# A change to a kernel

A Trainium2 kernel in raw Bass. Each change is traced through the code before it is run; then its result is given, and at the end why.

## The inputs

From the reference program:

~~~python
D_MODEL = 1024
BATCH = 1
SEQ = 512
DEPTH = 1
ROPE_THETA = 500000.0
EPS = 1e-6
Q_BLOCK = 128
NEG = -1e30
MLA_HEADS = 8
MLA_NOPE = 64
MLA_ROPE = 32
MLA_QK = MLA_NOPE + MLA_ROPE
MLA_V = 64
MLA_Q_LORA = 768
MLA_KV_LORA = 256
NSA_HEADS = 8
NSA_KV_GROUPS = 2
NSA_REP = NSA_HEADS // NSA_KV_GROUPS
NSA_HEAD = 64
NSA_ROT = NSA_HEAD // 4
CMP_LEN = 32
CMP_STRIDE = 16
CMP_HIDDEN = 256
SEL_LEN = 64
SEL_TOP = 8
SEL_Q_BLOCK = 64
WINDOW = 256
N_NSA_BRANCH = 3
FORCE_BONUS = 1e4
KV_W = NSA_KV_GROUPS * NSA_HEAD
N_BRANCH = 2
D_FF = -(-8 * D_MODEL // (3 * 256)) * 256
N_MOD = 6
IN_SIZES = (MLA_Q_LORA, MLA_KV_LORA, MLA_ROPE, NSA_HEADS * NSA_HEAD,
            KV_W, KV_W, KV_W, KV_W, KV_W, KV_W,
            NSA_HEADS * N_NSA_BRANCH, D_MODEL, D_MODEL)
D_IN = sum(IN_SIZES)
DEPTH_2 = 2
HEAD_DIM = 64
N_HEADS = D_MODEL // HEAD_DIM
N_HEADS_A = N_HEADS // 4
N_HEADS_B = N_HEADS // 4
N_HEADS_C = N_HEADS - N_HEADS_A - N_HEADS_B
WIDTH_A = N_HEADS_A * HEAD_DIM
def setup_inputs(seed=0):
    out = dict(first_inputs(seed))
    for name, value in second_inputs(seed + 1).items():
        if name != "x":
            out[name + "_2"] = value
    return out
def setup_inputs(seed=0):
    import zlib
    import numpy as np
    out = dict(_drawn_inputs(seed))
    spreads = {}
    factors = {'norm1_gain': 8.0,
     'mla_q_a_gain': 8.0,
     'mla_kv_a_gain': 8.0,
     'mla_q_gain': 8.0,
     'mla_k_gain': 8.0,
     'nsa_q_gain': 8.0,
     'nsa_kc_gain': 8.0,
     'nsa_ks_gain': 8.0,
     'nsa_kw_gain': 8.0,
     'cmp_pos_k': 8.0,
     'cmp_w1_k': 3.048,
     'cmp_w2_k': 3.172,
     'cmp_pos_v': 4.097,
     'norm2_gain': 7.092,
     'g_mix_2': 2.992,
     'lambda_k1_2': 4.108,
     'lambda_q2_2': 2.84,
     'g_diff_2': 42.848,
     'g_ffn_2': 7.945,
     'conv_b_2': 15.498,
     'g_final_2': 22.924}
    for name, (base, spread) in spreads.items():
        noise = np.random.default_rng([zlib.crc32(name.encode()), seed]).standard_normal(out[name].shape)
        drawn = base * np.exp(spread * noise) if base else spread * noise
        out[name] = __import__('jax').numpy.asarray(drawn.astype(out[name].dtype))
    for name, factor in factors.items():
        out[name] = (out[name] * factor).astype(out[name].dtype)
    return out
~~~

## The kernel

This version passes the check below. Parts that the changes do not touch are left out, as marked.

~~~python
import math
from contextlib import ExitStack
import numpy as np
import concourse.bass as bass
from concourse import mybir
D_MODEL, SEQ = 1024, 512
P = 128
KD = D_MODEL // P
TT = SEQ // P
LAYERS = 2
MLA_HEADS, MLA_NOPE, MLA_ROPE, MLA_V = 8, 64, 32, 64
MLA_QK = MLA_NOPE + MLA_ROPE
Q_LORA, KV_LORA = 768, 256
HEADS, GROUPS, HD = 8, 2, 64
REP = HEADS // GROUPS
# ... lines 16 to 21 left out
D_FF = 2816
FB = D_FF // P
SLAB, PIECE = 2048, 512
EPS = 1e-6
NEG = 1e30
N_MOD = 6
TAIL = 312
TAIL_VW, TAIL_G, TAIL_PE = 128, 256, 280
THETA = 500000.0
LAM_INIT = [0.8 - 0.6 * math.exp(-0.3 * layer) for layer in range(LAYERS)]
DIFF = 32
N_IN, N_TAIL, N_QB, N_KVB, N_GATE, N_OM, N_ON, N_WOUT = 8, 2, 3, 1, 8, 2, 2, 4
N_UP, N_DOWN, N_IN2 = D_FF // 128, FB // 2, 12
PER_LAYER = N_IN2 + N_WOUT + N_UP + N_DOWN
# ... lines 36 to 41 stand in the diff
                  ("conv_w", LAYERS * 3 * 2 * FB), ("conv_b", LAYERS * 2 * FB)):
    COLS[_name] = sum(n for _, n in COLS.values()), _n
NCOL = sum(n for _, n in COLS.values())
ROWS = {}
for _name, _n in (("mla_q", MLA_QK), ("mla_k", MLA_QK), ("q", HD), ("kc", HD), ("ks", HD), ("kw", HD),
                  ("diff", LAYERS * HD), ("lq1", LAYERS * DIFF), ("lk1", LAYERS * DIFF),
# ... lines 48 to 61 left out
def build(nc, xT_d, slabs_d, ada_d, c_d, cols_d, rows_d, consts_d, strips_d, pos_d, cpos_d,
# ... lines 63 to 65 left out
    ds = bass.ds
    ctx = ExitStack()
    with ctx:
        def sb(name, shape, dt=f32):
            return ctx.enter_context(nc.sbuf_tensor(name, shape, dt))
        def sem(name):
            return ctx.enter_context(nc.semaphore(name))
        xT = sb("xT", [P, KD, SEQ])
        raw = sb("raw", [P, 2, SLAB])
        w_hi = sb("w_hi", [P, 2, SLAB], f32r)
        w_lo = sb("w_lo", [P, 2, SLAB], f32r)
        aux = sb("aux", [P, 2, D_MODEL])
        cols = sb("cols", [P, NCOL])
# ... lines 79 to 81 left out
        mod = sb("mod", [P, N_ADA])
# ... lines 83 to 93 left out
        def at(name, offset, shape, dt=f32):
            n = 4 * int(np.prod(shape[1:]))
            assert offset + n <= arena_size, (name, offset + n)
            return nc.alloc_sbuf_tensor_at(name, shape, dt, offset=arena_at + offset)
# ... lines 98 to 149 left out
        ada_last = at("ada_last", 0, [P, 2, D_MODEL])
# ... lines 151 to 161 left out
        t3 = at("t3", 49152, [P, KD + 1, SEQ])
        f_hi = at("f_hi", 0, [P, KD, SEQ], f32r)
        f_lo = at("f_lo", 16384, [P, KD, SEQ], f32r)
        a_hi = at("a_hi", 32768, [P, FB, SEQ], f32r)
        a_lo = at("a_lo", 77824, [P, FB, SEQ], f32r)
        u_hi = at("u_hi", 86016, [P, KD, SEQ], f32r)
# ... lines 168 to 173 stand in the diff
        T2a = at("T2a", 57344, [P, 8, SEQ])
        T2b = aux[:].rearrange("p a (b s) -> p (a b) s", s=SEQ)
        ring_2 = at("ring_2", 81920, [P, 9, SEQ])
# ... lines 177 to 187 left out
        PS = ctx.enter_context(nc.psum_tensor("PS", [P, 8, 512], f32))
# ... lines 189 to 200 left out
        def col(name, i=0, n=1):
            a = COLS[name][0]
            return cols[:, a + i:a + i + n]
# ... lines 204 to 220 left out
        slab_loaded = [sem("slab_loaded0"), sem("slab_loaded1")]
        hi_done, slab_split, slab_used = sem("hi_done"), sem("slab_split"), sem("slab_used")
# ... lines 223 to 228 left out
        part_ready, part_hi, part_low = sem("part_ready"), sem("part_hi"), sem("part_low")
# ... lines 230 to 232 left out
        up_drained, up_first = sem("up_drained"), sem("up_first")
        silu_ready, prod_ready, act_hi_ready = sem("silu_ready"), sem("prod_ready"), sem("act_hi_ready")
        gain_hi, gain_low = sem("gain_hi"), sem("gain_low")
        tok_sum, tok_root, tok_inv = sem("tok_sum"), sem("tok_root"), sem("tok_inv")
        conv_started, conv_ready = sem("conv_started"), sem("conv_ready")
# ... lines 238 to 260 left out
        early_hi, early_low, up_scaled = sem("early_hi"), sem("early_low"), sem("up_scaled")
        last_taken_act, last_taken_dve = sem("last_taken_act"), sem("last_taken_dve")
        turned = sem("turned")
        turned_act, turned_dve = sem("turned_act"), sem("turned_dve")
# ... lines 265 to 271 stand in the diff
            def load_first_ada(k):
                for u in (0, 1):
                    sp.dma_start(first_row(k, u), ada_d[KD * u + k]).then_inc(ada_first_loaded[k], 16)
            def load_slab(slot, n):
                src = slabs_d[n] if isinstance(n, int) else slabs_d[ds(n, 1)].rearrange("o p f -> (o p) f")
                sp.dma_start(raw[:, slot, :], src).then_inc(slab_loaded[slot], 16)
            def load_ada(slot, n, home):
                sp.dma_start(home[:, slot, :], ada_d[n]).then_inc(ada_loaded[slot], 16)
# ... lines 280 to 305 left out
            def some_ada(o, part, home, first=None, ks=range(KD)):
                for k in ks:
                    if o + k >= 2:
                        sp.wait_ge(ada_used, o + k - 1)
                    if first and k < 2:
                        sp.wait_ge(*first)
                    load_ada(k % 2, KD * part + k, home)
            for s in (0, 1):
                sp.wait_ge(slab_split, s + 1)
# ... lines 315 to 323 left out
            for q in range(6):
                sp.wait_ge(slab_split, gates2 + q - 1)
# ... lines 326 to 331 left out
            for i in range(4):
                some_ada(3 * KD, 5, ada_last, first=(slab_used, up0 + N_UP), ks=(2 * i, 2 * i + 1))
                if i < 3:
                    two_slabs(down0 + 2 + i)
            with sp.Fori(down0 + 5, N_SLABS // 2) as i:
# ... lines 337 to 343 stand in the diff
            sp.wait_ge(stored, 16 * KD // 2)
        @block.gpsimd
        def _(pool):
# ... lines 347 to 365 stand in the diff
                def low(j):
                    pool.wait_ge(piece_hi, 4 * n + j + 1)
                    nc.gpsimd.tensor_tensor(w_lo[:, n, cuts[j]], raw[:, n, cuts[j]], w_hi[:, n, cuts[j]].bitcast(f32),
                                            ALU.subtract).then_inc(piece_split, 1)
                for j in range(4):
                    nc.gpsimd.tensor_tensor(w_hi[:, n, cuts[j]], raw[:, n, cuts[j]], zero[:, 0:PIECE], ALU.add
# ... lines 372 to 374 left out
                pool.drain().then_inc(hi_done, 1)
                low(3)
                pool.drain().then_inc(slab_split, 1)
# ... lines 378 to 382 left out
            def rotate(x, tmp, n):
                half = MLA_ROPE // 2
                x1, x2 = x[:, :, :, 0:half], x[:, :, :, half:MLA_ROPE]
# ... lines 386 to 427 left out
            for n in range(N_IN, 2 * n_pieces):
                split(n % 2, n, n // 2, piece=PIECE,
                      size=4 * TAIL if n < N_IN + N_TAIL else 2 * Q_LORA if n < N_IN + N_TAIL + N_QB else SLAB)
# ... lines 431 to 433 left out
            def run(n0, n1):
# ... lines 435 to 440 left out
                if n1 % 2:
                    split(0, n1 - 1, n1 // 2)
            mlp0 = 2 * n_pieces + N_GATE + N_OM + N_ON + N_WOUT
            at = 2 * n_pieces + 2
            for n in [mlp0] + [mlp0 + N_UP + N_DOWN + layer * PER_LAYER + first for layer in range(LAYERS)
                               for first in (0, N_IN2 + N_WOUT)]:
                run(at, n)
# ... lines 448 to 453 stand in the diff
                self.meets = self.slab = self.drain = self.norms = self.bank = 0
                self.tile = self.value = self.map = self.pair = self.acopies = self.dcopies = 0
                self.turn = self.turn_a = self.turn_d = self.part = self.ffn = self.conv = 0
                self.x = self.free = self.pairs = self.roots = self.mixes = 0
# ... lines 458 to 469 left out
        M_SLOTS, P_SLOTS, PT_SLOTS, P_PAIRS = 2, 4, 3, 8
        FILL = (6, 1, 1, 1, 1)
        FILL_2 = (1, 1, 1, 1, 1, 1)
        class Plan:
            def __init__(self, jobs):
# ... lines 475 to 626 left out
        def _(pe):
# ... lines 628 to 633 left out
            def norm(t, residual=True, warm=16):
                ks = (3, 6, 7, 5) if residual else range(KD)
                for k in ks:
                    if residual and k < 6:
                        pe.wait_ge(pair_ready, at_.pairs + 1)
                        at_.pairs += 1
                    else:
                        pe.wait_ge(sq_ready, KD * at_.norms + k + 1)
                    last = nc.tensor.matmul(PS[:, 0, :], mean_w, t[:, k, :], start=not residual and k == 0,
                                            stop=k == ks[-1])
                last.then_inc(mean_ready, 1)
                at_.norms += 1
                for _ in range(warm):
                    nc.tensor.matmul(PS[:, 7 if residual else 3, 0:256], ident, causal[:, 0:256], start=True, stop=True)
# ... lines 648 to 654 left out
            def part_waits(n=KD):
                base = at_.part
                at_.part += n
                return lambda k: pe.wait_ge(part_low, base + k + 1)
# ... lines 659 to 745 left out
            def project(hi, lo, n, ready, bank_ready=None, after=None, by_bank=1, first=0):
                for s in range(first, n):
                    pe.wait_ge(slab_split, at_.slab + 1)
                    slab_features(at_.slab % 2, 2, 1024, lambda k: hi[:, 2 * s + k, :], lambda k: lo[:, 2 * s + k, :],
                                  lambda b: b, s == 0, s == n - 1, ready=lambda k: ready(2 * s + k),
                                  bank_ready=bank_ready if s == 0 else None, banks_signal=s == n - 1,
                                  order=range(KD) if s == n - 1 or s < by_bank - 1 else None,
                                  after=after if s == n - 1 else None)
                    at_.slab += 1
            def project_ffn(t, mean):
                def bank_ready(b):
                    if b in (2, 3):
                        pe.wait_ge(up_drained, at_.ffn - (3 - b))
                    else:
                        pe.wait_ge(act_low_ready, at_.ffn - (2 if b >= 4 else 1 - b))
                def one(slot, n, k0, start, stop):
                    pe.wait_ge(slab_split, n + 1)
                    def part(t, k):
                        kk = k0 + k
                        return (t[:, kk, :] if isinstance(kk, int)
                                else t[:, ds(kk, 1), :].rearrange("p o f -> p (o f)"))
                    slab_features(slot, 2, 1024, lambda k: part(a_hi, k), lambda k: part(a_lo, k),
                                  lambda b: b, start, stop, bank_ready=bank_ready if start else None,
                                  order=(4, 5, 6, 7, 2, 0, 3, 1) if start else range(KD) if stop else None,
                                  banks_signal=stop, after=mean_of_first(t) if stop and mean else None)
                base, par = at_.slab, at_.slab % 2
                pe.wait_ge(act_low_ready, at_.ffn - 2)
                one(par, base, 0, True, False)
                with pe.Fori(0, N_DOWN // 2 - 1) as i:
                    for s in (1, 2):
                        one((par + s) % 2, 2 * i + (base + s), 4 * i + 2 * s, False, False)
                for s in (N_DOWN - 2, N_DOWN - 1):
                    if s == N_DOWN - 1:
# ... lines 779 to 784 stand in the diff
                              lambda b: 2 * quarter + b, True, True, ready=ready, bank_ready=bank_ready,
                              order=(0, 1) if first_signal and not ready else None, first_signal=first_signal)
            def gates():
                ready, par = part_waits(), at_.slab % 2
# ... lines 789 to 796 left out
                at_.drain += N_GATE
            def early_pair(base, layer):
# ... lines 799 to 803 left out
                feature_slab_fill(base % 2, 0, base, u_hi, u_lo,
                                  lambda k: pe.wait_ge(early_low, KD * layer + k + 1), up_first, bank_free_of)
# ... lines 806 to 808 left out
            def ffn_up(early=None):
                base, par, drained = at_.slab, at_.slab % 2, at_.ffn
                ready = part_waits()
# ... lines 812 to 1109 left out
            project(m_hi, m_lo, N_WOUT, part_waits(),
                    lambda b: pe.wait_ge(bank_free, at_.free + 8 + b + 1), mean_of_first(t3), by_bank=2)
            at_.free += 16
            def mlp(t, mean=False, early=None):
# ... lines 1114 to 1121 stand in the diff
                a0, d0 = at_.turn_a, at_.turn_d
                drained5 = at_.drain + 5
                def two_turned(n):
# ... lines 1125 to 1150 left out
                m0, base, act0 = at_.map, at_.turn_d, at_.turn_a
# ... lines 1152 to 1195 left out
        def _(act):
# ... lines 1197 to 1199 left out
            def norm(t, hi, shift=None, residual=True):
                A(small[:, 8:9], eps_c, ACT.Sqrt)
                for k in range(KD):
                    if residual:
                        act.wait_ge(x_ready, at_.x + k + 1)
                    A(PS[:, k, :] if residual and k in (0, 2, 4) else t[:, k, :], xT[:, k, :], ACT.Square
                      ).then_inc(sq_ready, 1)
                if residual:
                    at_.x += KD
                at_.norms += 1
                act.wait_ge(mean_ready, at_.norms)
                at_.roots += 1
                A(t[:, KD, :] if residual else PS[:, 1, :], PS[:, 0, :], ACT.Sqrt, bias=eps_c).then_inc(root_ready, 1)
                if hi is not None:
                    high_parts(t, hi, shift)
# ... lines 1215 to 1429 left out
            def mla_also(step):
# ... lines 1431 to 1441 left out
                if step - 1 in mla_step and mla_step[step - 1] % 2 == 0:
                    n = mla_step[step - 1]
                    act.wait_ge(mla_turned, n + 1)
                    A(mla_turns[n][1], PS[0:MLA_QK, 3, :], ACT.Copy, scale=q_gain[0:MLA_QK, :]).then_inc(mla_act, 1)
# ... lines 1446 to 1451 left out
            for q in range(N_GATE):
                act.wait_ge(slab_used, at_.slab + q + 1)
# ... lines 1454 to 1456 left out
            for k in range(KD):
                act.wait_ge(part_ready, at_.part + k + 1)
                A(m_hi[:, k, :], PS[:, k, :] if k < 2 else mrg[:, k, :], ACT.Copy).then_inc(part_hi, 1)
            at_.part += KD
            at_.slab += N_GATE + N_OM + N_ON + N_WOUT
            def early_parts(t, gain):
                A(small[:, 8:9], eps_c, ACT.Sqrt)
                for k in range(KD):
                    act.wait_ge(x_ready, at_.x + k + 1)
                    A(PS[:, k, :] if k in (0, 2, 4) else t[:, k, :], xT[:, k, :], ACT.Square).then_inc(sq_ready, 1)
                    A(u_hi[:, k, :], xT[:, k, :], ACT.Copy, scale=gain[:, k:k + 1]).then_inc(early_hi, 1)
                at_.x += KD
                at_.norms += 1
                act.wait_ge(mean_ready, at_.norms)
# ... lines 1471 to 1481 stand in the diff
                        act.wait_ge(up_first, 4 * i + (f0 + 2 * half + slabs))
                    else:
                        act.wait_ge(slab_used, 4 * i + (fill0 + 2 * half + slabs))
                def one(i, half, b, early=False):
# ... lines 1486 to 1514 stand in the diff
                for b in (0, 1):
# ... lines 1516 to 1524 stand in the diff
                evacuate(lambda c, tt: z2[:, ds(c, 1), tt, :], 5)
                act.wait_ge(lam_summed, layer + 1)
                A(small[:, 4:6], small[:, 4:6], ACT.Exp).then_inc(lam_ready, 1)
                turn0 = at_.turn
                def two_taken(n):
                    _, _, acts, _ = two_turns[n]
# ... lines 1531 to 1538 left out
                act.wait_ge(slab_used, at_.slab)
# ... lines 1540 to 1544 left out
                def o2_high(n, i):
                    act.wait_ge(turned, at_.turn + n + 1)
                    A(o2_splits[i][1], PS[:, 3, :], ACT.Copy).then_inc(turned_act, 1)
# ... lines 1548 to 1568 left out
        def _(dve):
# ... lines 1570 to 1572 left out
            def then(_ins):
                dve.drain()
# ... lines 1575 to 1583 left out
            def norm(t, hi, lo, scale, shift=None, kept=None):
                at_.norms += 1
                at_.roots += 1
                dve.wait_ge(root_ready, at_.roots)
                inv = t[:, KD, :] if kept is None else kept[:]
                then(V.reciprocal(inv, t[:, KD, :]))
                scaled(t, hi, lo, inv, scale, shift)
# ... lines 1591 to 1778 left out
            def modulate_more(o0, part, home, c):
                for k in range(KD):
                    modulate_one(o0 + k, KD * part + k, home, c)
# ... lines 1782 to 1801 left out
            then(V.scalar_tensor_tensor(out=norm1_b, in0=col("ada_b", KD, KD), scalar=1.0, in1=col("norm1", 0, KD),
                                        op0=ALU.add, op1=ALU.mult))
# ... lines 1804 to 1996 left out
            then(V.tensor_tensor(mod[:, 2 * KD:5 * KD], mod[:, 2 * KD:5 * KD], col("ada_b", 2 * KD, 3 * KD), ALU.add))
# ... lines 1998 to 2002 left out
            def merged_low(k, total):
                dve.wait_ge(part_hi, at_.part + k + 1)
                V.tensor_tensor(m_lo[:, k, :], total, m_hi[:, k, :].bitcast(f32), ALU.subtract).then_inc(part_low, 1)
            def gate_nsa(k):
# ... lines 2007 to 2009 left out
                V.tensor_tensor(o if k < 2 else mrg[:, k, :], o, mrg[:, k, :], ALU.add).then_inc(part_ready, 1)
# ... lines 2011 to 2016 left out
            dve.wait_ge(banks_drained, N_IN // 2 + 1 + N_GATE)
            banks(gate_mla)
            at_.slab += N_ON
            banks(gate_nsa)
            for k in range(2, KD):
# ... lines 2022 to 2077 stand in the diff
                for b in (0, 1):
# ... lines 2079 to 2093 stand in the diff
                for chunk, parts in enumerate((((0, 8, DIFF), (256, 8, DIFF)), ((256, 4, HD),), ((0, 4, HD),),
                                               ((0, 8, HD),), ((0, 8, HD),))):
                    dve.wait_ge(banks_drained, drained + chunk + 1)
# ... lines 2097 to 2111 left out
                def two_taken(n):
                    _, _, _, dves = two_turns[n]
# ... lines 2114 to 2189 left out
    first = np.concatenate([qn, kc, vc, ks, vs, cq, ckv], 1)
# ... lines 2191 to 2200 left out
    for layer in range(LAYERS):
# ... lines 2202 to 2246 left out
~~~

## The check

Each version is built for the chip and then run in the instruction-level simulator with its race detector on. The run must end, and the outputs must be finite and agree with the reference within bounds. A version can fail by a data race, a semaphore race, a deadlock, NaN or inf, wrong values, a read of memory that it has not written, or a refusal by the build. The simulator fills memory that was never written with NaN and refuses most reads of bytes that still belong to an earlier tile.

## Change 1, to the kernel above

~~~diff
--- before.py
+++ after.py
@@ -36,6 +36,30 @@
 N_SLABS = (N_IN + N_TAIL + N_QB + N_KVB + N_GATE + N_OM + N_ON + N_WOUT + N_UP + N_DOWN
            + LAYERS * PER_LAYER)
 N_ADA = N_MOD * KD
+HALVED = N_UP - 4
+OPERAND = {"M1": "A11", "M5": "S1", "M4": "A22", "M6": "S2", "M2": "A12", "M3": "S4", "M7": "S3"}
+RING = 8
+class Products:
+    def __init__(self, n_slabs):
+        self.order = []
+        for n in range(n_slabs + 1):
+            if n < n_slabs:
+                self.order += [("M1", n), ("M5", n)]
+            if n > 0:
+                self.order.append(("M4", n - 1))
+            if n < n_slabs:
+                self.order += [("M6", n), ("M2", n), ("M3", n), ("M7", n)]
+        self.at = {p: j for j, p in enumerate(self.order)}
+        self.done, self.pool_low, self.dve_low = [], [], []
+        done = pool = vec = 0
+        for what, _ in self.order:
+            done += what != "M4"
+            vec += OPERAND[what] in ("S1", "S4")
+            pool += OPERAND[what] in ("A11", "S2", "A12", "S3")
+            self.done.append(done)
+            self.pool_low.append(pool)
+            self.dve_low.append(vec)
+PRODUCTS = Products(HALVED)
 COLS = {}
 for _name, _n in (("norm1", KD), ("norm2", KD), ("q_a", Q_LORA // P), ("kv_a", KV_LORA // P),
                   ("mix", LAYERS * KD), ("ffn", LAYERS * KD), ("final", KD), ("ada_b", N_ADA),
@@ -168,6 +192,17 @@
         u_lo = at("u_lo", 102400, [P, KD, SEQ], f32r)
         tg, tv = aux[:, 0, 0:SEQ], aux[:, 0, SEQ:2 * SEQ]
         tsg = aux[:, 1, 0:SEQ]
+        a_all = at("a_all", 32768, [P, FB, SEQ])
+        b_hi = at("b_hi", 77824, [P, FB, SEQ], f32r)
+        b_lo = at("b_lo", 32768, [P, FB, SEQ], f32r)
+        xs_hi = [at(f"xs_hi{i}", 77824 + 8192 * i, [P, 4, 256], f32r) for i in range(4)]
+        xs_lo = [at(f"xs_lo{i}", 81920 + 8192 * i, [P, 4, 256], f32r) for i in range(4)]
+        x_sums = [at(f"x_sum{i}", o, [P, 4, 256]) for i, o in enumerate((40960, 45056, 67584, 71680))]
+        g_all = at("g_all", 110592, [P, 2, 2, SEQ])
+        g_one = at("g_one", 114688, [P, SEQ])
+        s_low = at("s_low", 118784, [P, 2, 4, 128])
+        w_sums = [s_low[:, 0], s_low[:, 1]] + [aux[:, 1, 512 * i:512 * i + 512].rearrange("p (k f) -> p k f", k=4)
+                                               for i in (0, 1)]
         z2 = at("z2", 32768, [P, 6, TT, 512])
         t4 = at("t4", 81920, [P, KD + 1, SEQ])
         T2 = at("T2", 0, [P, 16, SEQ])
@@ -265,7 +300,31 @@
         scores_ready, scores_masked, probs_ready = sem("scores_ready"), sem("scores_masked"), sem("probs_ready")
         probsT_ready, copied_act, copied_dve = sem("probsT_ready"), sem("copied_act"), sem("copied_dve")
         pv_done, out_used = sem("pv_done"), sem("out_used")
+        x_shifted = sem("x_shifted")
+        plain_first, plain_silu, plain_done = sem("plain_first"), sem("plain_silu"), sem("plain_done")
+        w_summed, op_hi, op_pool_low, op_dve_low = sem("w_summed"), sem("op_hi"), sem("op_pool_low"), sem("op_dve_low")
+        op_used, snapped = sem("op_used"), sem("snapped")
+        c11_taken, c12_taken, c21_taken, c22_taken = (sem("c11_taken"), sem("c12_taken"), sem("c21_taken"),
+                                                      sem("c22_taken"))
+        gates_silu, pair_done, b_hi_ready, b_low_ready = (sem("gates_silu"), sem("pair_done"), sem("b_hi_ready"),
+                                                          sem("b_low_ready"))
         stored = sem("stored")
+        UP0 = N_IN + N_TAIL + N_QB + N_KVB + N_GATE + N_OM + N_ON + N_WOUT
+        HALVED0 = UP0 + N_UP - HALVED
+        F_HALVED = N_UP - HALVED
+        def ring_slot(t, j):
+            return t[:, j % RING // 4, 512 * (j % 4):512 * (j % 4) + 512].rearrange("p (k f) -> p k f", k=4)
+        def operand(j):
+            what, n = PRODUCTS.order[j]
+            name = OPERAND[what]
+            if name[0] == "S":
+                return w_sums[int(name[1]) - 1]
+            r, c = int(name[1]) - 1, int(name[2]) - 1
+            return slab_blocks(n)[:, 4 * c:4 * c + 4, 128 * r:128 * r + 128]
+        def slab_blocks(n):
+            return raw[:, (HALVED0 + n) % 2, :].rearrange("p (k f) -> p k f", k=KD)
+        def halves_of(n):
+            return g_all[:, n // 2 % 2] if n % 2 == 0 else a_all[:, F_HALVED + n - 1:F_HALVED + n + 1, :]
         block = ctx.enter_context(nc.Block())
         @block.sync
         def _(sp):
@@ -337,7 +396,7 @@
                 two_slabs(i)
             sp.wait_ge(slab_split, N_SLABS - 2)
             load_slab(0, N_SLABS - 1)
-            first = KD * (4 + LAYERS)
+            first = KD * (4 + LAYERS) + 4
             for k in range(0, KD, 2):
                 sp.wait_ge(part_ready, first + k + 2)
                 sp.dma_start(out_d[:, k:k + 2, :], t3[:, k:k + 2, :]).then_inc(stored, 16)
@@ -347,19 +406,36 @@
             nc.gpsimd.memset(zero_c[:], 0.0).then_inc(zero_ready, 1)
             pool.wait_ge(zero_ready, 1)
             zero = zero_c[:, 0:1].to_broadcast([P, SLAB])
-            def split(slot, n, nth, first=False, piece=SLAB, size=SLAB):
+            class Own:
+                skipped = 0
+            own = Own()
+            def split(slot, n, nth, halved_done=None, piece=SLAB, size=SLAB):
                 pool.wait_ge(slab_loaded[slot], 16 * nth + 16)
-                if not first:
+                if halved_done:
+                    pool.wait_ge(op_used, halved_done)
+                    pool.wait_ge(slab_used, n - 1)
+                else:
                     pool.wait_ge(slab_used, n - 1)
                 cuts = [slice(a, min(a + piece, size)) for a in range(0, size, piece)]
                 for c in cuts:
                     high = nc.gpsimd.tensor_tensor(w_hi[:, slot, c], raw[:, slot, c], zero[:, 0:c.stop - c.start], ALU.add)
                 high.then_inc(hi_done, 1)
-                pool.wait_ge(hi_done, n + 1)
+                pool.wait_ge(hi_done, n + (1 - own.skipped))
                 for c in cuts:
                     low = nc.gpsimd.tensor_tensor(w_lo[:, slot, c], raw[:, slot, c], w_hi[:, slot, c].bitcast(f32),
                                                   ALU.subtract)
                 low.then_inc(slab_split, 1)
+            def halved_low():
+                for j, (what, n) in enumerate(PRODUCTS.order):
+                    name = OPERAND[what]
+                    if name in ("S1", "S4"):
+                        continue
+                    if name == "A22":
+                        pool.wait_ge(w_summed, 4 * n + 4)
+                    pool.wait_ge(op_hi, j + 1)
+                    nc.gpsimd.tensor_tensor(ring_slot(w_lo, j), operand(j), ring_slot(w_hi, j).bitcast(f32), ALU.subtract
+                                            ).then_inc(slab_split if name == "A22" else op_pool_low, 1)
+                own.skipped += HALVED
             def split_first(n):
                 pool.wait_ge(slab_loaded[n], 16)
                 cuts = [slice(a, a + PIECE) for a in range(0, SLAB, PIECE)]
@@ -448,6 +524,11 @@
                 at = n + (4 if (n - mlp0 - N_UP - N_DOWN) % PER_LAYER == N_IN2 + N_WOUT else 2)
                 for k in range(n, at):
                     split(k % 2, k, k // 2, piece=PIECE)
+                if n == mlp0:
+                    halved_low()
+                    at = HALVED0 + HALVED
+                    split(0, at, at // 2, PRODUCTS.done[PRODUCTS.at["M7", HALVED - 1]])
+                    at += 1
             run(at, N_SLABS)
         class Place:
             def __init__(self):
@@ -779,6 +860,75 @@
                         pe.wait_ge(act_low_ready, at_.ffn)
                     one((par + s) % 2, base + s, 2 * s, False, s == N_DOWN - 1)
                 at_.slab += N_DOWN
+            def project_halves(t):
+                base, par = at_.slab, at_.slab % 2
+                def bank_ready(b):
+                    if b > 3:
+                        pe.wait_ge(c11_taken, HALVED)
+                    else:
+                        pe.wait_ge(c12_taken, HALVED)
+                        pe.wait_ge(c21_taken, HALVED if b == (HALVED - 1) % 4 else HALVED - 1)
+                for s in range(N_DOWN):
+                    pe.wait_ge(slab_split, base + s + 1)
+                    if s == 0:
+                        pe.wait_ge(b_low_ready, 2)
+                    slab_features((par + s) % 2, 2, 1024, lambda k: b_hi[:, 2 * s + k, :], lambda k: b_lo[:, 2 * s + k, :],
+                                  lambda b: b, s == 0, s == N_DOWN - 1,
+                                  ready=(lambda k: pe.wait_ge(b_low_ready, 2 * s + k + 1)) if s else None,
+                                  bank_ready=bank_ready if s == 0 else None,
+                                  order=(4, 6, 7, 5, 2, 3, 0, 1) if s == 0 else range(KD) if s == N_DOWN - 1 else None,
+                                  banks_signal=s == N_DOWN - 1)
+                at_.slab += N_DOWN
+            def up_halves():
+                ready = part_waits()
+                for half in (0, 1):
+                    for u in (0, 1):
+                        n = at_.slab + 2 * half + u
+                        feature_slab_fill(n % 2, 2 * half + u, n, f_hi, f_lo, ready if half == u == 0 else None,
+                                          plain_first)
+                f4 = {"11": (0, 0), "12": (0, 256), "21": (4, 0), "22": (4, 256)}
+                def moving(what, k):
+                    if what in ("M1", "M2", "M3"):
+                        k0, q0 = f4[{"M1": "11", "M2": "21", "M3": "22"}[what]]
+                        return (f_hi[:, k0 + k, q0:q0 + 256], f_lo[:, k0 + k, q0:q0 + 256])
+                    i = {"M5": 0, "M6": 1, "M7": 2, "M4": 3}[what]
+                    return xs_hi[i][:, k, :], xs_lo[i][:, k, :]
+                for j, (what, n) in enumerate(PRODUCTS.order):
+                    if what == "M4":
+                        pe.wait_ge(slab_split, HALVED0 + n + 1)
+                        pe.wait_ge(c22_taken, n + 1)
+                    elif what in ("M5", "M3"):
+                        pe.wait_ge(op_dve_low, PRODUCTS.dve_low[j])
+                    else:
+                        pe.wait_ge(op_pool_low, PRODUCTS.pool_low[j])
+                    if n == 0 and what in ("M5", "M6", "M7", "M4"):
+                        pe.wait_ge(part_low, at_.part + {"M5": 1, "M6": 3, "M7": 2, "M4": 4}[what])
+                    if what == "M1":
+                        if n < 2:
+                            pe.wait_ge(plain_done, n + 1)
+                        if n >= 4:
+                            pe.wait_ge(c21_taken, n - 3)
+                    if what == "M5" and n >= 4:
+                        pe.wait_ge(c12_taken, n - 3)
+                    if what == "M2":
+                        if n < 2:
+                            pe.wait_ge(plain_done, n + 3)
+                        if n >= 4:
+                            pe.wait_ge(c11_taken, n - 3)
+                    if what in ("M6", "M3", "M7"):
+                        pe.wait_ge(snapped, 3 * n + {"M6": 1, "M3": 2, "M7": 3}[what])
+                    out = (PS[:, 4 + n % 4, 0:256] if what == "M2" else PS[:, n % 4, 256:512] if what in ("M5", "M3")
+                           else PS[:, n % 4, 0:256])
+                    wh, wl = ring_slot(w_hi, j), ring_slot(w_lo, j)
+                    for k in range(4):
+                        xh, xl = moving(what, k)
+                        first = what in ("M1", "M2") and k == 0
+                        nc.tensor.matmul(out, wh[:, k, :], xh, start=first, stop=False, skip_group_check=True)
+                        nc.tensor.matmul(out, wh[:, k, :], xl, start=False, stop=False, skip_group_check=True)
+                        last = nc.tensor.matmul(out, wl[:, k, :], xh, start=False, stop=k == 3, skip_group_check=True)
+                    last.then_inc(slab_used if what == "M4" else op_used, 1)
+                at_.part += 4
+                at_.slab += N_UP
             def feature_slab_fill(slot, quarter, n, hi, lo, ready=None, first_signal=None, bank_ready=None):
                 pe.wait_ge(slab_split, n + 1)
                 slab_features(slot, 8, 256, lambda k: hi[:, k, :], lambda k: lo[:, k, :],
@@ -1114,8 +1264,11 @@
                 if early is None:
                     norm(t3)
                     at_.x += KD
-                ffn_up(early)
-                project_ffn(t, mean)
+                    up_halves()
+                    project_halves(t)
+                else:
+                    ffn_up(early)
+                    project_ffn(t, mean)
             mlp(t4)
             for layer in range(LAYERS):
                 counts = turned_counts(two_turns)
@@ -1471,11 +1624,84 @@
                 at_.roots += 1
                 A(t[:, KD, :], PS[:, 4, :], ACT.Sqrt, bias=eps_c).then_inc(root_ready, 1)
                 high_parts(t, f_hi)
+            def mlp_halves():
+                shift = mod[:, 3 * KD:4 * KD]
+                norm(t3, f_hi, shift)
+                for k in range(KD):
+                    act.wait_ge(part_low, at_.part - KD + k + 1)
+                    A(t3[:, k, :], t3[:, k, :], ACT.Identity, bias=shift[:, k:k + 1]).then_inc(x_shifted, 1)
+                for n, i in enumerate((0, 2, 1, 3)):
+                    act.wait_ge(part_ready, at_.part + n + 1)
+                    A(xs_hi[i][:], x_sums[i][:], ACT.Copy).then_inc(part_hi, 1)
+                at_.part += 4
+                def plain(f):
+                    half, b = divmod(f, 2)
+                    if b == 0:
+                        act.wait_ge(plain_first, 2 * half + 1)
+                    else:
+                        act.wait_ge(slab_used, at_.slab + 2 * half + 1)
+                    if f > 0:
+                        act.wait_ge(plain_done, f)
+                    A(g_one[:], PS[:, 4 * half + b, :], ACT.Silu).then_inc(plain_silu, 1)
+                def high(j):
+                    what, n = PRODUCTS.order[j]
+                    name = OPERAND[what]
+                    if j < RING:
+                        act.wait_ge(slab_used, HALVED0 - 1 + j // 4)
+                    elif PRODUCTS.order[j - RING][0] == "M4":
+                        act.wait_ge(slab_used, HALVED0 + PRODUCTS.order[j - RING][1] + 1)
+                    else:
+                        act.wait_ge(op_used, PRODUCTS.done[j - RING])
+                    if name[0] == "S":
+                        act.wait_ge(w_summed, 4 * n + {"S1": 1, "S3": 2, "S2": 3, "S4": 4}[name])
+                    else:
+                        act.wait_ge(slab_loaded[(HALVED0 + n) % 2], 16 * ((HALVED0 + n) // 2) + 16)
+                    A(ring_slot(w_hi, j), operand(j), ACT.Copy).then_inc(op_hi, 1)
+                def b_high(f):
+                    if f < F_HALVED:
+                        act.wait_ge(plain_done, f + 1)
+                    else:
+                        act.wait_ge(pair_done, HALVED // 2 if f > 15 else (f - F_HALVED) // 2 + 1)
+                    A(b_hi[:, f, :], a_all[:, f, :], ACT.Copy).then_inc(b_hi_ready, 1)
+                plain(0)
+                plain(1)
+                for j in range(4):
+                    high(j)
+                plain(2)
+                plain(3)
+                for j in range(4, RING):
+                    high(j)
+                for p, (what, n) in enumerate(PRODUCTS.order):
+                    to = halves_of(n)
+                    if what == "M4":
+                        act.wait_ge(slab_used, HALVED0 + n + 1)
+                        A(to[:, 1, 0:256], PS[:, n % 4, 0:256], ACT.Copy).then_inc(c21_taken, 1)
+                        if n % 2 == 0:
+                            act.drain()
+                            act.wait_ge(c12_taken, n + 1)
+                            act.wait_ge(c22_taken, n + 1)
+                            A(to, to, ACT.Silu).then_inc(gates_silu, 1)
+                    if what == "M1":
+                        if n % 2 == 0 and n >= 4:
+                            act.wait_ge(pair_done, n // 2 - 1)
+                        act.wait_ge(op_used, PRODUCTS.done[p])
+                        A(to[:, 0, 0:256], PS[:, n % 4, 0:256], ACT.Copy).then_inc(snapped, 1)
+                    if what == "M5":
+                        act.wait_ge(op_used, PRODUCTS.done[p])
+                        A(to[:, 1, 256:512], PS[:, n % 4, 256:512], ACT.Copy).then_inc(snapped, 1)
+                    if what == "M6":
+                        act.wait_ge(op_used, PRODUCTS.done[p])
+                        A(to[:, 0, 256:512], PS[:, n % 4, 0:256], ACT.Copy).then_inc(snapped, 1)
+                        if n == HALVED - 1:
+                            for f in range(8):
+                                b_high(f)
+                    if p + RING < len(PRODUCTS.order):
+                        high(p + RING)
+                for f in range(8, FB):
+                    b_high(f)
+                at_.slab += N_UP + N_DOWN
             def mlp(layer):
-                if layer is None:
-                    norm(t3, f_hi, mod[:, 3 * KD:4 * KD])
-                else:
-                    early_parts(t3, col("ffn", layer * KD, KD))
+                early_parts(t3, col("ffn", layer * KD, KD))
                 fill0, f0 = at_.slab, at_.ffn
                 def filled(i, half, b, slabs):
                     if b == 0:
@@ -1486,29 +1712,24 @@
                     f = 4 * i + (2 * half + b)
                     fi = ds(f, 1)
                     g = PS[:, 4 * half + b, :]
-                    if layer is None:
-                        filled(i, half, b, 1)
-                        A(tsg, g, ACT.Silu).then_inc(silu_ready, 1)
+                    if early:
+                        act.wait_ge(up_scaled, 2 * layer + b + 1)
                     else:
-                        if early:
-                            act.wait_ge(up_scaled, 2 * layer + b + 1)
-                        else:
-                            filled(i, half, b, 2)
-                        for t, bank, fb in ((tg, 4 * half + b, 0), (tv, 4 * half + 2 + b, FB)):
-                            w = COLS["conv_w"][0] + (layer * 3 + 2) * 2 * FB + fb
-                            c = COLS["conv_b"][0] + layer * 2 * FB + fb
-                            last = A(t, PS[:, bank, :], ACT.Identity, scale=cols[:, ds(f + w, 1)],
-                                     bias=cols[:, ds(f + c, 1)])
-                        last.then_inc(conv_started, 1)
-                        act.wait_ge(conv_ready, 4 * i + (at_.conv + 2 * half + b + 1))
-                        A(g, tg, ACT.Silu).then_inc(silu_ready, 1)
+                        filled(i, half, b, 2)
+                    for t, bank, fb in ((tg, 4 * half + b, 0), (tv, 4 * half + 2 + b, FB)):
+                        w = COLS["conv_w"][0] + (layer * 3 + 2) * 2 * FB + fb
+                        c = COLS["conv_b"][0] + layer * 2 * FB + fb
+                        last = A(t, PS[:, bank, :], ACT.Identity, scale=cols[:, ds(f + w, 1)],
+                                 bias=cols[:, ds(f + c, 1)])
+                    last.then_inc(conv_started, 1)
+                    act.wait_ge(conv_ready, 4 * i + (at_.conv + 2 * half + b + 1))
+                    A(g, tg, ACT.Silu).then_inc(silu_ready, 1)
                     act.wait_ge(prod_ready, 4 * i + (f0 + 2 * half + b + 1))
                     A(a_hi[:, fi, :], g.unsqueeze(1), ACT.Copy).then_inc(act_hi_ready, 1)
-                if layer is not None:
-                    for half in (0, 1):
-                        for b in (0, 1):
-                            one(0, half, b, half == 0)
-                with act.Fori(0 if layer is None else 1, FB // 4) as i:
+                for half in (0, 1):
+                    for b in (0, 1):
+                        one(0, half, b, half == 0)
+                with act.Fori(1, FB // 4) as i:
                     for half in (0, 1):
                         for b in (0, 1):
                             one(i, half, b)
@@ -1516,9 +1737,8 @@
                     one(FB // 4, 0, b)
                 at_.slab += N_UP + N_DOWN
                 at_.ffn += FB
-                if layer is not None:
-                    at_.conv += FB
-            mlp(None)
+                at_.conv += FB
+            mlp_halves()
             act.dma_start(strip2[:], strips_d[1]).then_inc(strip_loaded, 16)
             for layer in range(LAYERS):
                 gained(t4, f_hi, col("mix", layer * KD, KD))
@@ -2022,56 +2242,130 @@
                 merged_low(k, mrg[:, k, :])
             at_.part += KD
             residual(N_WOUT, t3, gt1)
+            def mlp_halves():
+                norm(t3, f_hi, f_lo, sc2, sh2)
+                dve.wait_ge(x_shifted, KD)
+                b11, b12, b21, b22 = (t3[:, k:k + 4, q:q + 256] for k in (0, 4) for q in (0, 256))
+                x1, x2, x3, x4 = x_sums
+                V.tensor_tensor(x1[:], b12, b11, ALU.subtract).then_inc(part_ready, 1)
+                then(V.tensor_tensor(x3[:], b22, b12, ALU.subtract).then_inc(part_ready, 1))
+                then(V.tensor_tensor(x2[:], b22, x1[:], ALU.subtract).then_inc(part_ready, 1))
+                V.tensor_tensor(x4[:], b21, x2[:], ALU.subtract).then_inc(part_ready, 1)
+                for n, i in enumerate((0, 2, 1, 3)):
+                    dve.wait_ge(part_hi, at_.part + n + 1)
+                    V.tensor_tensor(xs_lo[i][:], x_sums[i][:], xs_hi[i][:].bitcast(f32), ALU.subtract
+                                    ).then_inc(part_low, 1)
+                at_.part += 4
+                def plain(f):
+                    half, b = divmod(f, 2)
+                    if b == 0:
+                        dve.wait_ge(plain_first, 2 * half + 2)
+                    else:
+                        dve.wait_ge(slab_used, at_.slab + 2 * half + 2)
+                    dve.wait_ge(plain_silu, f + 1)
+                    V.tensor_tensor(a_all[:, f, :], g_one[:], PS[:, 4 * half + 2 + b, :], ALU.mult).then_inc(plain_done, 1)
+                def sums(n):
+                    w = slab_blocks(n)
+                    a11, a12, a21, a22 = (w[:, k:k + 4, f:f + 128] for f in (0, 128) for k in (0, 4))
+                    s1, s2, s3, s4 = w_sums
+                    dve.wait_ge(slab_loaded[(HALVED0 + n) % 2], 16 * ((HALVED0 + n) // 2) + 16)
+                    V.tensor_tensor(s1, a21, a22, ALU.add).then_inc(w_summed, 1)
+                    if n > 0:
+                        dve.wait_ge(op_pool_low, PRODUCTS.pool_low[PRODUCTS.at["M7", n - 1]])
+                    then(V.tensor_tensor(s3, a11, a21, ALU.subtract).then_inc(w_summed, 1))
+                    then(V.tensor_tensor(s2, s1, a11, ALU.subtract).then_inc(w_summed, 1))
+                    V.tensor_tensor(s4, a12, s2, ALU.subtract).then_inc(w_summed, 1)
+                def low(what, n):
+                    j = PRODUCTS.at[what, n]
+                    dve.wait_ge(op_hi, j + 1)
+                    V.tensor_tensor(ring_slot(w_lo, j), operand(j), ring_slot(w_hi, j).bitcast(f32), ALU.subtract
+                                    ).then_inc(op_dve_low, 1)
+                def used(what, n):
+                    dve.wait_ge(op_used, PRODUCTS.done[PRODUCTS.at[what, n]])
+                def take_22(n):
+                    used("M7", n)
+                    to = halves_of(n)[:, 1, 256:512]
+                    V.tensor_tensor(to, PS[:, n % 4, 0:256], to, ALU.add).then_inc(c22_taken, 1)
+                def multiply(i):
+                    dve.wait_ge(gates_silu, i + 1)
+                    dve.wait_ge(c21_taken, 2 * i + 2)
+                    dve.drain()
+                    to = halves_of(2 * i + 1)
+                    V.tensor_tensor(to, halves_of(2 * i), to, ALU.mult).then_inc(pair_done, 1)
+                def b_low(f):
+                    dve.wait_ge(b_hi_ready, f + 1)
+                    V.tensor_tensor(b_lo[:, f, :], a_all[:, f, :], b_hi[:, f, :].bitcast(f32), ALU.subtract
+                                    ).then_inc(b_low_ready, 1)
+                plain(0)
+                plain(1)
+                sums(0)
+                low("M5", 0)
+                plain(2)
+                plain(3)
+                low("M3", 0)
+                for n in range(HALVED):
+                    if n > 0:
+                        take_22(n - 1)
+                    if n + 1 < HALVED:
+                        sums(n + 1)
+                        low("M5", n + 1)
+                    if n > 0 and n % 2 == 0:
+                        multiply(n // 2 - 1)
+                    used("M2", n)
+                    to = halves_of(n)[:, 0, :]
+                    V.tensor_tensor(to[:, 0:256], PS[:, 4 + n % 4, 0:256], to[:, 0:256], ALU.add).then_inc(c11_taken, 1)
+                    if n + 1 < HALVED:
+                        low("M3", n + 1)
+                    used("M3", n)
+                    dve.wait_ge(snapped, 3 * n + 3)
+                    V.tensor_tensor(to[:, 256:512], PS[:, n % 4, 256:512], to[:, 256:512], ALU.add).then_inc(c12_taken, 1)
+                take_22(HALVED - 1)
+                for f in range(8):
+                    b_low(f)
+                multiply(HALVED // 2 - 1)
+                for f in range(8, FB):
+                    b_low(f)
+                at_.slab += N_UP
+                modulate_more(3 * KD, 5, ada_last, aux[:, 0, :])
+                then(V.tensor_tensor(gt2, gt2, col("ada_b", 5 * KD, KD), ALU.add))
+                residual(N_DOWN, t4, gt2, col("mix", 0, KD))
             def mlp(layer):
-                if layer is None:
-                    norm(t3, f_hi, f_lo, sc2, sh2)
-                else:
-                    norm(t3, f_hi, f_lo, col("ffn", layer * KD, KD))
+                norm(t3, f_hi, f_lo, col("ffn", layer * KD, KD))
                 f0 = at_.ffn
                 def one(i, half, b):
                     f = 4 * i + (2 * half + b)
                     n = 4 * i + (f0 + 2 * half + b + 1)
                     g = PS[:, 4 * half + b, :]
                     dve.drain()
-                    if layer is None:
-                        if b == 0:
-                            dve.wait_ge(up_first, 4 * i + (f0 + 2 * half + 2))
-                        else:
-                            dve.wait_ge(slab_used, 4 * i + (at_.slab + 2 * half + 2))
-                        dve.wait_ge(silu_ready, n)
-                        V.tensor_tensor(g, tsg, PS[:, 4 * half + 2 + b, :], ALU.mult).then_inc(prod_ready, 1)
-                        dve.drain().then_inc(up_drained, 1)
-                    else:
-                        dve.wait_ge(conv_started, 4 * i + (at_.conv + 2 * half + b + 1))
-                        for tap in (1, 0):
-                            for t, bank, fb in ((tg, 4 * half + b, 0), (tv, 4 * half + 2 + b, FB)):
-                                w = COLS["conv_w"][0] + (layer * 3 + tap) * 2 * FB + fb
-                                sh = 2 - tap
-                                V.scalar_tensor_tensor(out=t[:, sh:], in0=PS[:, bank, 0:SEQ - sh],
-                                                       scalar=cols[:, ds(f + w, 1)], in1=t[:, sh:],
-                                                       op0=ALU.mult, op1=ALU.add)
-                            last = dve.drain()
-                        last.then_inc(conv_ready, 1)
-                        dve.drain().then_inc(up_drained, 1)
-                        dve.wait_ge(silu_ready, n)
-                        V.tensor_tensor(g, g, tv, ALU.mult).then_inc(prod_ready, 1)
-                        dve.drain()
+                    dve.wait_ge(conv_started, 4 * i + (at_.conv + 2 * half + b + 1))
+                    for tap in (1, 0):
+                        for t, bank, fb in ((tg, 4 * half + b, 0), (tv, 4 * half + 2 + b, FB)):
+                            w = COLS["conv_w"][0] + (layer * 3 + tap) * 2 * FB + fb
+                            sh = 2 - tap
+                            V.scalar_tensor_tensor(out=t[:, sh:], in0=PS[:, bank, 0:SEQ - sh],
+                                                   scalar=cols[:, ds(f + w, 1)], in1=t[:, sh:],
+                                                   op0=ALU.mult, op1=ALU.add)
+                        last = dve.drain()
+                    last.then_inc(conv_ready, 1)
+                    dve.drain().then_inc(up_drained, 1)
+                    dve.wait_ge(silu_ready, n)
+                    V.tensor_tensor(g, g, tv, ALU.mult).then_inc(prod_ready, 1)
+                    dve.drain()
                     dve.wait_ge(act_hi_ready, n)
                     V.tensor_tensor(a_lo[:, ds(f, 1), :], g.unsqueeze(1), a_hi[:, ds(f, 1), :].bitcast(f32), ALU.subtract
                                     ).then_inc(act_low_ready, 1)
-                if layer is not None:
+                for b in (0, 1):
+                    if b == 0:
+                        dve.wait_ge(up_first, f0 + 2)
+                    else:
+                        dve.wait_ge(slab_used, at_.slab + 2)
+                    for bank in (b, 2 + b):
+                        V.tensor_tensor(PS[:, bank, :], PS[:, bank, :], t3[:, KD, :], ALU.mult)
+                    dve.drain().then_inc(up_scaled, 1)
+                for half in (0, 1):
                     for b in (0, 1):
-                        if b == 0:
-                            dve.wait_ge(up_first, f0 + 2)
-                        else:
-                            dve.wait_ge(slab_used, at_.slab + 2)
-                        for bank in (b, 2 + b):
-                            V.tensor_tensor(PS[:, bank, :], PS[:, bank, :], t3[:, KD, :], ALU.mult)
-                        dve.drain().then_inc(up_scaled, 1)
-                    for half in (0, 1):
-                        for b in (0, 1):
-                            one(0, half, b)
-                with dve.Fori(0 if layer is None else 1, FB // 4) as i:
+                        one(0, half, b)
+                with dve.Fori(1, FB // 4) as i:
                     for half in (0, 1):
                         for b in (0, 1):
                             one(i, half, b)
@@ -2079,15 +2373,11 @@
                     one(FB // 4, 0, b)
                 at_.slab += N_UP
                 at_.ffn += FB
-                if layer is not None:
-                    at_.conv += FB
-                if layer is None:
-                    modulate_more(3 * KD, 5, ada_last, aux[:, 0, :])
-                    then(V.tensor_tensor(gt2, gt2, col("ada_b", 5 * KD, KD), ALU.add))
-                following = 0 if layer is None else layer + 1
-                residual(N_DOWN, t4 if following < LAYERS else t3, gt2 if layer is None else None,
+                at_.conv += FB
+                following = layer + 1
+                residual(N_DOWN, t4 if following < LAYERS else t3, None,
                          col("mix", following * KD, KD) if following < LAYERS else None)
-            mlp(None)
+            mlp_halves()
             for layer in range(LAYERS):
                 at_.slab += N_IN2
                 drained = N_IN // 2 + 1 + N_GATE + 5 * layer
~~~

### Trace

1. Hunks in order.
- Constants: HALVED = 22-4 = 18 and `Products`, 126 entries, with running counts `done`, `pool_low`, `dve_low`.
- Buffers: a_all (32768..77824), b_hi (77824..122880), b_lo over a_all, xs_hi/xs_lo, x_sums, g_all, g_one, s_low, w_sums (s_low and aux row 1).
- New semaphores and index helpers; HALVED0 = 34, F_HALVED = 4.
- SP: `first` gains 4.
- Pool: `split` gains `halved_done`; `halved_low`; slab 52 is split by hand.
- PE: `project_halves`, `up_halves`, banks 0..7.
- ACT and DVE: `mlp_halves`; the `layer is None` branches go.

2. Is the algebra right? `sums` gives s1=a21+a22, s3=a11-a21, s2=s1-a11, s4=a12-s2. The moving side gives x1=b12-b11, x3=b22-b12, x2=b22-x1, x4=b21-x2. These are Winograd's. Bank n%4 columns 0:256 hold M1, then +M6, +M7, +M4. Columns 256:512 hold M5, then +M3. Snapshots are M1, M5 and M1+M6. C11=M2+M1, C12=(M5+M3)+(M1+M6), C22=(M1+M6+M7)+M5, C21=M1+M6+M7+M4. All four are right.

3. M5 has `start=False`; what does it add to? M1's `start=first` clears the bits of the whole bank, and the Trainium skill (PSUM) says a later write without the flag overwrites where the bit is clear. M5 therefore overwrites columns 256:512. M2 starts its own bank 4+n%4. M1(n) for n>=4 waits `c21_taken` n-3; M4(n-4) waited `c22_taken`, which DVE issues after C12 of n-4, so the bank is finished.

4. Counts in the pool. For n = mlp0 = 30, (30-30-22-11)%49 = 16 = N_IN2+N_WOUT, so slabs 30..33 are split as before. hi_done then stands at 34. `split(0, 52, 26, ...)` waits hi_done 52+1-18 = 35, which its own high supplies. slab_split gets one per A22, so it is 52 before slab 52. slab_used gets one per M4. Slab 52 takes slot 0; the last entries there are j=120..123, and M7(17) is j=124, so `done[M7,17]` frees it. Split 53 follows slab_used 52, after M4(17). `run(53, 63)` starts odd; the old sequence already calls run(65, 79), but the body of `run` is left out.

5. Ring slots at the start: high(0..3) waits slab_used 33 (slab 32, slot 0 finished), high(4..7) waits 34 (slab 33). Later entries wait on entry j-8, through op_used or, for M4, slab_used. Pool and DVE write w_lo after op_hi j+1, so the same wait covers w_lo.

6. Can raw be overwritten too soon? SP reloads a slot on slab_split, which A22's low raises after `w_summed` 4n+4 and op_hi. ACT's and Pool's A11 and A12 reads come earlier on those queues. Closed.

7. w_sums reuse: sums(n+1) overwrites s1 after DVE's own low(M5,n), which waited ACT's copy. Before s3 it waits pool_low of M7(n), covering S3 and S2. s4 was consumed by low(M3,n) one trip earlier. Closed.

8. Is there a cycle at start? ACT: plain 0,1, high 0..3, plain 2,3, high 4..7. DVE: plain 0,1, sums(0), low(M5,0) needing op_hi 2, plain 2,3, low(M3,0) needing op_hi 5, then sums(1). high(7) is M5(1) and needs w_summed 5, raised by sums(1) before its s3 wait. That wait needs Pool's M7(0), op_hi 6. No cycle.

9. Middle trip, n=6: indices are M1=41, M5=42, M4(5)=43, M6=44, M2=45, M3=46, M7=47. DVE takes C22 of 5, does sums(7), then low(M5,7) at j=49, copied by ACT after p=41. multiply(2) needs c21_taken 6, from ACT's M4(5), whose PE wait c22_taken 6 is already given. ACT at M1(6) wants pair_done 2, given at n=4. The silu for gate 4 sits at M4(4), p=36, and wants c12 and c22 counts of 5, already given. Closed.

10. Last trip, n=17: after M6(17) ACT writes b_hi 0..7 (77824..94208), which covers xs 0 and 1, read only by M5 and M6, both finished. Blocks 8..15 (xs 2 and 3) follow M4(17). Blocks 16..21 cover g_all and s_low and wait pair_done 9. DVE's b_low(0..7) needs only those first eight highs, then multiply(8) gives pair_done 9. No cycle. b_lo replaces a_all block by block after b_hi_ready.

11. Other overlaps: x_sums[0] lies in a_all blocks 4,5, written by M1(1)'s snapshot; PE passed M6(0), which waited part_low +3. t3 begins at block 8, written at n=5, after the moving sums exist. g_one shares g_all's second half, written at n=2; M2(1) waited plain_done 4. aux row 1 takes tsg's place. Closed.

12. Silu of a gate slab waits c12 and c22 but not c11. DVE issues C11 before C12, and the Trainium skill calls DVE a strict FIFO; c12 implies C11. ACT drains for its own writes. multiply drains and waits c21.

13. Removed waits: at_.ffn no longer advances in the first MLP on any printed engine path, and up_first, silu_ready, prod_ready, up_drained and act_low_ready no longer rise there. The part counts rise by 4 on PE, ACT and DVE, and SP adds 4. These agree. project_halves: banks 4..7 wait c11 18; bank 1 waits c21 18, the others 17; b_low gates each k.

14. Same-bank overlap: ACT's M1 snapshot reads bank n%4 columns 0:256 after M1, while M5 may write columns 256:512 with no wait on `snapped`. M6 against M5's snapshot, M3 against M6's snapshot, and M7 against DVE's C12 read are alike. The Trainium skill (PSUM) says two engines in one bank and quadrant collide on hardware even at disjoint columns. The bytes themselves never overlap unordered: M6, M3 and M7 wait `snapped` 3n+1, 3n+2, 3n+3 before touching snapshotted columns. Whether the simulator's detector judges bytes or banks cannot be read from the code; this stays open.

15. Legality: each PSUM add has one PSUM input; Pool touches only SBUF; all operands start at partition 0. New regions end at 122880, the old end of a_lo. Closed.

16. Byte ordering, counts, algebra and progress all close. The one exposure is step 14, met first at M1(0)/M5(0) if banks are judged whole. The riskiest access is ACT's snapshot `PS[:, n % 4, 0:256]`, closed at byte level by PE's `pe.wait_ge(snapped, 3 * n + ...)`. The forecast is a pass, with a PSUM bank conflict as the rival.

Verdict before the run: it passes the check (chance of passing: 64 in 100).

### Result

The version failed with a data race.

~~~text
PsumBankConflict: PSUM bank conflict (core 0): Activation READ(PS) and the earlier PE WRITE(PS) both use PSUM bank 0, partitions 0-31, and nothing orders them: the earlier instruction is PE instruction #2528 and engine Activation is only synchronized with PE instructions through #2516.
Prior Instruction I-4280 :  PE Matmult out=[dt.float32@PS_set+256:[[4096, 128], [1, 256]]] in=[dt.float32r@xs_hi0_114_set+768:[[1024, 128], [1, 256]], dt.float32r@w_lo_set+896:[[4096, 128], [1, 128]]] start_tensor_calc=False stop_tensor_calc=True tile_size=(128, 128) tile_position=(0, 0)  update:S[op_used]++1
Current Instruction I-12568 : ACT Activation wait:S[op_used]>=1 out=[dt.float32@g_all_126_set:[[2048, 128], [1, 256]]] in=[dt.float32@PS_set:[[4096, 128], [1, 256]], 0, 1, 0] func=ActivationFunctionType.Copy  update:S[snapped]++1
~~~

## Trying a fix

Step 14 found this: PE #2528 is the last matmul of M5(0), in columns 256:512 of bank 0; `op_used` 1 orders Activation's M1 snapshot only through #2516. Reads must be ordered by whole bank, including the M6 snapshot against M3 and the C12 read against M7.

~~~diff
--- before.py
+++ after.py
@@ -917,5 +917,5 @@
                             pe.wait_ge(c11_taken, n - 3)
                     if what in ("M6", "M3", "M7"):
-                        pe.wait_ge(snapped, 3 * n + {"M6": 1, "M3": 2, "M7": 3}[what])
+                        pe.wait_ge(snapped, 3 * n + {"M6": 2, "M3": 3, "M7": 3}[what])
                     out = (PS[:, 4 + n % 4, 0:256] if what == "M2" else PS[:, n % 4, 256:512] if what in ("M5", "M3")
                            else PS[:, n % 4, 0:256])
@@ -1685,5 +1685,5 @@
                         if n % 2 == 0 and n >= 4:
                             act.wait_ge(pair_done, n // 2 - 1)
-                        act.wait_ge(op_used, PRODUCTS.done[p])
+                        act.wait_ge(op_used, PRODUCTS.done[p + 1])
                         A(to[:, 0, 0:256], PS[:, n % 4, 0:256], ACT.Copy).then_inc(snapped, 1)
                     if what == "M5":
@@ -2317,5 +2317,5 @@
                     if n + 1 < HALVED:
                         low("M3", n + 1)
-                    used("M3", n)
+                    used("M7", n)
                     dve.wait_ge(snapped, 3 * n + 3)
                     V.tensor_tensor(to[:, 256:512], PS[:, n % 4, 256:512], to[:, 256:512], ALU.add).then_inc(c12_taken, 1)
~~~

ACT snapshots M1 after M5, and M6 waits for both snapshots. M3 waits for the third; DVE reads C12 after M7, before the `c22_taken` that M4 awaits. M5(n) needs nothing from ACT's M1(n) trip or later, and M7(n) nothing from C12(n), so no cycle appears. No count changes. The remaining risk is a second fault in the large change, such as an overlap or a count resting on left-out lines; a pass is likelier. Chance of passing: 72 in 100.

The patched version failed with a data race.

~~~text
RaceCondition: Single-core race (core 0)
WRITE(s_low_128) without proper synchronization with prior op READ(s_low_128) which is DVE instruction #638, but this WRITE is only synchronized with DVE instructions through #637.
Prior Instruction I-15973 : DVE TensorTensor wait:S[op_hi]>=8 out=[dt.float32r@w_lo_set+3584:[[4096, 128], [1, 512]]] in=[dt.float32@s_low_128_set:[[1024, 128], [1, 512]], dt.float32@w_hi_set+3584:[[4096, 128], [1, 512]]] op=AluOpType.subtract  update:S[op_dve_low]++1
Current Instruction I-15984 : DVE TensorTensor wait:S[slab_loaded0]>=304 out=[dt.float32@s_low_128_set:[[1024, 128], [1, 512]]] in=[dt.float32@raw_set+128:[[4096, 128], [256, 4], [1, 128]], dt.float32@raw_set+1152:[[4096, 128], [256, 4], [1, 128]]] op=AluOpType.add  update:S[w_summed]++1
~~~

### A second try, on top of the first

The run shows the first fault gone and another that it hid. DVE #638 is `low("M5", 1)`: its wait is `op_hi` 8, and it reads `s1` in `s_low`. The current instruction is `s1` of `sums(2)`: its wait is `slab_loaded0` 304, for slab 36. Between them DVE waits for M2(0) and M7(0). PE issues both before M5(1), whose `op_dve_low` wait would show #638 finished. With odd n, `multiply` and its drain do not stand between. The change's `sums` trusted queue order, as step 7 did. For `sums(1)`, `plain_silu` 4 follows plain(2)'s `plain_done`, issued after `low("M5", 0)`. A repair must finish DVE's own earlier reads before `s1` is written, in every trip. A wait on PE's M5 would also delay the slab sums behind that product, so a drain at the head of `sums` is the smaller cure.

~~~diff
--- before.py
+++ after.py
@@ -2269,4 +2269,5 @@
                     a11, a12, a21, a22 = (w[:, k:k + 4, f:f + 128] for f in (0, 128) for k in (0, 4))
                     s1, s2, s3, s4 = w_sums
+                    dve.drain()
                     dve.wait_ge(slab_loaded[(HALVED0 + n) % 2], 16 * ((HALVED0 + n) // 2) + 16)
                     V.tensor_tensor(s1, a21, a22, ALU.add).then_inc(w_summed, 1)
~~~

The drain completes every earlier DVE instruction, so the `s1` write follows the `low("M5", n)` read in every trip; `s3`, `s2` and `s4` already follow drains or Pool's count. It waits only for issued DVE work, changes no semaphore count and can close no cycle. The other in-place sums and slot reuses appear ordered through PE or ACT. The remaining risk lies in parts not yet simulated: later trips, slab 52, `b_low` and the left-out `residual` and `modulate_one`. Chance of passing: 73 in 100.

The patched version passed the check.

The pass confirms both repairs together, and the patched version was not run on a chip. It cures both faults and keeps the seven products. It gives up M5 running beside M1's snapshot, M6 beside M5's, M3 beside M6's, and M7 beside the C12 read. "With odd n" does not describe the reported case: `low("M5", 1)` is issued in trip 0, which has no `multiply` because of `if n > 0 and n % 2 == 0:`. Reads issued in odd trips have none after them either, while those issued in even trips from 2 on are followed by `multiply` and its drain.

## Why change 1 failed

Two rules decide the case. The first comes from the check's message and the PSUM page of the Trainium skill: TensorE writes and another engine's reads in one bank and quadrant need an order even at disjoint columns. Before the change, the first MLP gave each feature block a whole bank, read only after `up_first` or `slab_used`, and `up_drained` and `act_low_ready` guarded the banks' reuse in `project_ffn`.

The second comes from the second message: the check does not take queue position as proof that a DVE read is over when a later DVE instruction overwrites the bytes. A drain, or a wait whose chain includes that read, supplies the proof. Before the change no weight sums existed; Pool alone split the weights, from `raw`.

The bank fault could do harm on a chip: the page measured TensorE write against ScalarE read as raising the error and mostly returning wrong data when the streams overlap. For the `s1` overwrite no harm on a chip is shown, so the drain is shown only to satisfy the check.

The trace in hindsight. Step 14 went wrong. It cited the page's rule, then wrote that bytes or banks "cannot be read from the code" and left it open. The page says to guard by bank and quadrant, not by address, so the pairs it named should have counted as unordered. Step 16 then closed the access "at byte level", the wrong unit. Its claims that byte ordering closes and that step 14 is the one exposure were false as well, since the `s1` overwrite is unordered in bytes.

Step 7 was wrong too, as the second run shows. ACT's copy proves that `s1` has been read by ACT, but DVE's own `low` reads it after that copy, and nothing in step 7 orders that read before the next write. The other weight sums are ordered by printed lines: `s3`, which DVE's `low` never reads, follows the wait for Pool, `s2` follows that wait and a drain, and `s4` follows the drains inside `sums`.

The silu waits of step 12 stand unchanged in the patched version, which passed.

To carry over. When two engines use one PSUM bank, check that every access by one, read or write, is ordered against every access by the other to that bank and quadrant, not only those to the same columns. Where an engine both reads and rewrites a buffer, look also for a drain or a returning wait between its own read and its next write.
